# A change to a kernel

A Trainium2 kernel in raw Bass. Each change is traced through the code before it is run; then its result is given, and at the end why.

## The inputs

From the reference program:

~~~python
D_MODEL = 1024
BATCH = 1
SEQ = 512
DEPTH = 1
CHUNK = 64
Q_BLOCK = 128
ROPE_THETA = 500000.0
EPS = 1e-6
NEG = -1e30
MLA_HEADS = 8
MLA_Q_LORA = 384
MLA_KV_LORA = 256
MLA_NOPE = 64
MLA_ROPE = 32
MLA_V = 64
DSA_HEADS = 8
DSA_HEAD_DIM = 64
DSA_ROT = DSA_HEAD_DIM // 4
IDX_HEADS = 8
IDX_DIM = 64
IDX_ROT = IDX_DIM // 4
DSA_TOPK_MAX = 256
N_GROUPS = 8
EXPERTS_PER_GROUP = 4
N_EXPERTS = N_GROUPS * EXPERTS_PER_GROUP
EXPERT_FF = 256
TOPK_IN_GROUP = 2
IN_SIZES = (
    MLA_Q_LORA,
    MLA_KV_LORA,
    MLA_ROPE,
    DSA_HEADS * DSA_HEAD_DIM,
    DSA_HEADS * DSA_HEAD_DIM,
    DSA_HEADS * DSA_HEAD_DIM,
    IDX_HEADS * IDX_DIM,
    IDX_DIM,
    IDX_HEADS,
    D_MODEL,
    D_MODEL,
)
IN_WIDTH = sum(IN_SIZES)
MEM_LEN = 256
HEAD_DIM = 64
SB_HEADS = 8
SB_WIDTH = SB_HEADS * HEAD_DIM
DIL_CONFIG = ((128, 1), (512, 4), (2048, 16))
N_DIL_GROUPS = 3
DIL_HEADS_PER_GROUP = 4
DIL_HEADS = N_DIL_GROUPS * DIL_HEADS_PER_GROUP
DIL_WIDTH = DIL_HEADS * HEAD_DIM
def setup_inputs(seed=0):
    out = dict(first_inputs(seed))
    for name, value in second_inputs(seed + 1).items():
        if name != "x":
            out[name + "_2"] = value
    return out
def setup_inputs(seed=0):
    import zlib
    import numpy as np
    out = dict(_drawn_inputs(seed))
    spreads = {}
    factors = {'mla_q_norm_g': 4.127,
     'mla_kv_norm_g': 3.608,
     'b_router_group': 4.617,
     'b_router_expert': 5.729,
     'g_mix_2': 5.387,
     'g_mem_2': 8.0,
     'g_q_dil_2': 8.0,
     'g_k_dil_2': 8.0,
     'g_q_mem_2': 8.0,
     'g_k_mem_2': 8.0,
     'b_gate_2': 8.0,
     'g_ffn_2': 41.086}
    for name, (base, spread) in spreads.items():
        noise = np.random.default_rng([zlib.crc32(name.encode()), seed]).standard_normal(out[name].shape)
        drawn = base * np.exp(spread * noise) if base else spread * noise
        out[name] = __import__('jax').numpy.asarray(drawn.astype(out[name].dtype))
    for name, factor in factors.items():
        out[name] = (out[name] * factor).astype(out[name].dtype)
    return out
~~~

## The kernel

This version passes the check below. Parts that the changes do not touch are left out, as marked.

~~~python
from contextlib import ExitStack
import numpy as np
import concourse.bass as bass
from concourse import mybir
F32 = mybir.dt.float32
F32R = mybir.dt.float32r
U32 = mybir.dt.uint32
I32 = mybir.dt.int32
ALU = mybir.AluOpType
ACT = mybir.ActivationFunctionType
AX = mybir.AxisListType
EPS = 1e-6
NEG = -1e30
CONST = {}
# ... lines 15 to 19 left out
    _at += _w
NCONST = -(-_at // 8) * 8
# ... lines 22 to 28 stand in the diff
def constants():
    f = np.float32
    c = np.zeros((128, NCONST), f)
    def put(name, a):
        o, w = CONST[name]
        c[:a.shape[0], o:o + w] = a.reshape(a.shape[0], w)
# ... lines 35 to 43 left out
    for name, rot in (("a", 32), ("b", 16)):
        half = rot // 2
        inv = f(500000.0) ** (-np.arange(half, dtype=f) * f(2.0) / f(rot))
        ang = np.arange(512, dtype=f)[:, None] * inv.astype(f)[None, :]
        co, si = np.cos(ang).astype(f), np.sin(ang).astype(f)
        co = np.stack([co, co], 1).reshape(4, 128, rot).transpose(1, 0, 2)
# ... lines 50 to 56 stand in the diff
        b = -(slopes[h] * gap.astype(f))
        bd[:, 256 * h:256 * h + 256] = np.where((gap >= 0) & (gap <= 128), b, f(NEG))
    gap = p[:, None] - p[None, :]
    for h in range(4):
        bd[:, 1024 + 128 * h:1152 + 128 * h] = np.where(gap >= 0, -(slopes[4 + h] * (gap * 4).astype(f)), f(NEG))
# ... lines 62 to 71 left out
def lay(i):
# ... lines 73 to 78 left out
    cq, ckv, kr, qb, kb, vb, qi, ki, wi, ga, gb = np.split(
# ... lines 80 to 114 left out
    consts, bd = constants()
    def put(name, a, rows):
        o, w = GAIN[name]
        g[:, o:o + w] = np.broadcast_to(a[None, :], (128, w)) if rows else a.reshape(w, 128).T
    for name, key in (("mix", "norm_mix_g"), ("ffn", "norm_ffn_g"), ("mix2", "g_mix_2"), ("mem2", "g_mem_2"),
                      ("ffn2", "g_ffn_2"), ("bg2", "b_gate_2"), ("cq", "mla_q_norm_g"), ("ckv", "mla_kv_norm_g")):
# ... lines 121 to 127 stand in the diff
    return {"wup": np.ascontiguousarray(wup).reshape(4096, 4096), "wdn": np.ascontiguousarray(wdn).reshape(4096, 2048),
            "x": i["x"][0], "mem": i["mem_2"][0], "weights": weights, "u": np.ascontiguousarray(u),
            "un": i["peer_u_2"][0], "vn": i["peer_v_2"][0], "grow": np.ascontiguousarray(np.broadcast_to(i["g_ffn_2"][0], (128, 1024))),
            "frow": np.ascontiguousarray(np.broadcast_to(i["norm_ffn_g"][0], (128, 1024))), "gains": g, "consts": consts, "bd": bd}, sizes
class Signal:
    def __init__(self, sem, base):
        self.sem, self.value, self.base = sem, base, base
    def __call__(self, count):
        return self.sem, self.base + count
    def up(self, by):
        self.value += by
        return self.sem, by
class Own:
    def __init__(self, sem):
        self.sem, self.n = sem, 0
# ... lines 143 to 146 left out
def r(a):
    return a.bitcast(F32R)
def span(k, w=128):
    return slice(w * k, w * k + w)
def program(nc, d, out, sizes):
    ctx = ExitStack()
    with ctx:
        def sb(name, shape, c, dt=F32):
            t = c.enter_context(nc.sbuf_tensor(name, shape, dt))
            return t[(slice(None),) * len(shape)]
# ... lines 157 to 163 left out
        def sem(name, new=False):
            if new or not spare:
                s = Signal(ctx.enter_context(nc.semaphore(name)), 0)
            else:
                s = spare.pop(0)
            if not new:
                taken.append(s)
            return s
# ... lines 172 to 174 left out
        def sems(names, new=False):
            return [sem(n, new) for n in names.split()]
        bank = [ctx.enter_context(nc.psum_tensor(f"bank{k}", [128, 512], F32))[:, :] for k in range(8)]
        C = sb("C", [128, NCONST], ctx)
        X, XC = sb2("X", [128, 4, 1024], ctx)
        HTh = XC.rearrange("p b (k n) -> p (b k) n", k=2)
        G = sb("G", [128, NGAIN], ctx)
        cc = lambda n: C[:, CONST[n][0]:CONST[n][0] + CONST[n][1]]
        gg = lambda n: G[:, GAIN[n][0]:GAIN[n][0] + GAIN[n][1]]
        ident = cc("ident")
        vs, as_ = Own(sem("dve_step").sem), Own(sem("act_step").sem)
# ... lines 186 to 189 left out
        NS = 3
# ... lines 191 to 215 left out
        def act_inverse_root(e, o, v):
            k = as_(e.activation(o, v, ACT.Ln))
            e.wait_ge(as_.sem, k)
            return e.activation(o, o, ACT.Exp, scale=-0.5)
# ... lines 220 to 231 left out
        def warm(e, times, bk, w=512):
# ... lines 233 to 238 left out
                self.ss, self.o, self.v, self.t = (sb(n + tag, [128, 4], c) for n in ("ss", "rt", "va", "tm"))
# ... lines 240 to 288 left out
        class Attention:
# ... lines 290 to 339 left out
            def dve(self, e, step):
# ... lines 341 to 354 left out
                if 0 <= n < self.n and n % 2:
# ... lines 356 to 359 left out
                    kn = self.keys(i)
                    e.tensor_copy(self.PT[n % len(self.PT)][:, 0:kn], self.banks[1][:, 0:kn]).then_inc(*self.keptV.up(1))
                n = step - 1
                if 0 <= n < self.n:
                    i, h = self.unit(n)
                    kn = self.keys(i)
# ... lines 366 to 375 left out
            def act(self, e, step):
# ... lines 377 to 383 left out
                if 0 <= n < self.n and n % 2 == 0:
# ... lines 385 to 388 left out
                    kn = self.keys(i)
                    e.activation(self.PT[n % len(self.PT)][:, 0:kn], self.banks[1][:, 0:kn], ACT.Copy).then_inc(*self.keptA.up(1))
                n = step - 1
                if 0 <= n < self.n:
                    i, h = self.unit(n)
                    kn = self.keys(i)
# ... lines 395 to 398 left out
                    e.activation(p, p if self.bias else self.banks[0][:, 0:kn], ACT.Exp, bias=self.NM[:, n:n + 1],
                                 scale=-1.0 if self.bias else self.scale, accum_out=self.RS[:, n:n + 1]).then_inc(*self.powered.up(1))
# ... lines 401 to 405 left out
        with ExitStack() as c0:
# ... lines 407 to 442 left out
            with ExitStack() as c1:
# ... lines 444 to 446 left out
                BI = sb("BI", [128, 4, 512], c1)
# ... lines 448 to 452 left out
                RH = [nc.alloc_sbuf_tensor_at(f"RH{n}", [128, 4096], F32, offset=at)[:, :] for n, at in enumerate((kaT_at, qaT_at))]
# ... lines 454 to 457 left out
                WB, sq, kiN = BI[:, 0, :], va[:, 0, 0:384], va[:, 1, :].rearrange("p (b f) -> p b f", b=4)
# ... lines 459 to 461 left out
                ss, rt, va_, tm = (sb(n, [128, 8], c2) for n in ("ssc", "rtc", "vac", "tmc"))
# ... lines 463 to 478 left out
                def act_quarter(e, t, j):
                    raw, hi, lo = quarter(t, j)
# ... lines 481 to 485 left out
                def dve_quarter(e, t, j):
                    raw, hi, lo = quarter(t, j)
# ... lines 488 to 493 left out
                def index_units(step):
                    lo, hi = (upto(s) + 2 if upto(s) else 0 for s in (step - 1, step))
# ... lines 496 to 509 left out
                def dve_index(e, j):
                    b, part = divmod(j, 16)
                    i = b + 1
                    kn = 128 * i + 128
# ... lines 514 to 537 left out
                with nc.Block() as block:
# ... lines 539 to 542 left out
                    def _(e):
                        for step in range(45):
                            n = step
                            if n < 40:
# ... lines 547 to 555 left out
                                if t < 6:
                                    hi, lo = RH[t % 2], W2[t % NS][1]
# ... lines 558 to 924 left out
        with ExitStack() as c0:
# ... lines 926 to 1144 left out
            SECOND = [(W2[0][0], UP[1][1], W2[0][1]), (W2[1][0], UP[0][1], W2[1][1]), (W2[2][0], WVH, W2[2][1]), (WM, UP[1][1], WMr)]
            stage = DN[0][0].rearrange("p (b n) -> p b n", b=4)
            FREE[21], FREE[22], FREE[23] = q_mm(4), q_mm(8), q_mm(12)
            JW = [[nc.alloc_sbuf_tensor_at(f"J{n}{s}", [128, 3072], F32, offset=w_at + 24576 * s + 12288 * (n == "h"))[:, :] for n in ("w", "h", "l")] for s in range(2)]
# ... lines 1149 to 1153 left out
            def act_job(e, t, part):
                if part == 0:
                    wait_weight(e, t)
                    if t >= 26:
                        e.wait_ge(*j_mm(4 * (t - 26) + 4))
                c = span(part, sizes[t] // 2)
                e.activation(r(JW[t % 2][1][:, c]), JW[t % 2][0][:, c], ACT.Copy).then_inc(*jw_hi.up(1))
            def dve_job(e, t, part):
                c = span(part, sizes[t] // 2)
                e.wait_ge(*jw_hi(2 * (t - 24) + part + 1))
                e.tensor_tensor(r(JW[t % 2][2][:, c]), JW[t % 2][0][:, c], JW[t % 2][1][:, c], ALU.subtract).then_inc(*jw_lo.up(1))
            def act_second(e, g):
                raw, hi, lo = SECOND[g]
# ... lines 1167 to 1173 left out
            def dve_second(e, g):
                raw, hi, lo = SECOND[g]
# ... lines 1176 to 1212 left out
            def pe_first_products(e):
# ... lines 1214 to 1216 left out
                for u in range(8):
                    g, j = divmod(u, 4)
                    e.wait_ge(*qw_lo(2 * g + 2))
                    hi, lo = (x.rearrange("p (k n) -> p k n", k=8) for x in SECOND[g][1:])
# ... lines 1221 to 1227 left out
                for u in range(8, 16):
# ... lines 1229 to 1231 left out
                    hi, lo = SECOND[g][1:]
# ... lines 1233 to 1252 left out
            with nc.Block() as block:
# ... lines 1254 to 1366 left out
                def _(e):
# ... lines 1368 to 1397 left out
                    for u in range(0, 16, 2):
# ... lines 1399 to 1404 left out
                        dst, scale = second_out(u)
                        e.activation(dst, bank[u % 8], ACT.Copy, scale=scale).then_inc(*q_keptA.up(1))
                @block.vector
                def _(e):
# ... lines 1409 to 1431 left out
                    for tb in range(4):
# ... lines 1433 to 1435 left out
                        e.tensor_tensor(XN[:, tb, 0:1024], X[:, tb, :], gg("final"), ALU.mult).then_inc(*f_gain.up(1))
                    dve_two_norms(e)
                    for u in range(1, 16, 2):
# ... lines 1439 to 1444 left out
                        dst, scale = second_out(u)
                        e.tensor_scalar(dst, bank[u % 8], scale, None, ALU.mult).then_inc(*q_keptV.up(1))
        release()
        with ExitStack() as c0:
# ... lines 1449 to 1453 left out
            dqT = sb("dqT", [128, 6, 512], ca)
            dkT = sb("dkT", [128, 6, 512], ca)
# ... lines 1456 to 1463 left out
            def dve_squares(e, sq, ss, var, src, width, used, inc):
                if used[1]:
                    e.wait_ge(*used)
                k = vs(e.tensor_tensor(sq, src, src, ALU.mult))
                e.wait_ge(vs.sem, k)
# ... lines 1469 to 1482 stand in the diff
                for name in ("sqT_", "skT_", "svT_"):
                    sb(name, [128, 4, 512], c1)
                Z = [sb(f"Z{n}", [128, 512], c1) for n in range(4)] + [oTm[:, n, :] for n in (0, 1)]
                A1 = [sb(f"A1{n}", [128, 512], c1) for n in range(2)] + [oTm[:, 2, :]]
# ... lines 1487 to 1500 stand in the diff
                        i = n // 8
                        e.wait_ge(*s_rows(i + 1))
                        for j in range(4):
                            f = e.transpose(bank[2 + i % 2][:, span(j)], ON[:, span(j)], ident)
                        f.then_inc(*s_flip.up(1))
# ... lines 1506 to 1514 stand in the diff
                            f = e.matmul(bank[2 + i % 2][:, span(h, 64)], PT[n % 2][:, span(j)], svs[:, j, span(h, 64)], start=j == 0, stop=j == i)
                        f.then_inc(*s_value.up(1))
                    n = step - 5
# ... lines 1518 to 1529 stand in the diff
                        i, h = divmod(n, 8)
                        kn = 128 * i + 128
                        if n:
                            e.wait_ge(*s_mask(n))
                        e.matmul(bank[0][:, 0:kn], qT[hd(h), h // 2, span(i)], kT[hd(h), h // 2, 0:kn], start=True, stop=True).then_inc(*s_score.up(1))
                def act_stick(e, step):
# ... lines 1536 to 1548 left out
                    if 0 <= n < 32 and n % 2 == 0:
                        kn = 128 * (n // 8) + 128
# ... lines 1551 to 1557 stand in the diff
                        e.wait_ge(*s_sum(n + 1))
                        z = Z[n % 6][:, 0:kn]
                        e.activation(z, z, ACT.Exp).then_inc(*s_power.up(1))
                    n = step - 2
                    if 0 <= n < 32:
                        kn = 128 * (n // 8) + 128
                        e.wait_ge(*s_mask(n + 1))
                        if n >= 3:
                            e.wait_ge(*s_sum(n - 2))
                        z, a = Z[n % 6][:, 0:kn], A1[n % 3][:, 0:kn]
                        k = as_(e.activation(a, z, ACT.Abs))
                        e.wait_ge(as_.sem, k)
                        k = as_(e.activation(a, a, ACT.Exp, scale=-1.0))
# ... lines 1571 to 1583 stand in the diff
                        z, a, p = Z[n % 6][:, 0:kn], A1[n % 3][:, 0:kn], SPL[n % 2][:, 0:kn]
                        e.wait_ge(*s_keep(n + 1))
                        k = vs(e.scalar_tensor_tensor(a, z, 0.0, a, ALU.max, ALU.add))
                        if n >= 2:
                            e.wait_ge(*s_sum(n - 1))
                        e.wait_ge(vs.sem, k)
# ... lines 1590 to 1602 stand in the diff
                    g, b = divmod(u - 16, 4)
                    return 28 + g, 256, lambda x, k: x[:, k, :] if g == 2 else cols(x[:, k, :], g, b)
                FREE[28] = FREE[29] = FREE[30] = j_mm(28)
                def pe_jobs(e, step):
                    u = step
                    if u < 28:
                        t, w, lhs = job(u)
                        hi, lo = JW[t % 2][1:]
                        if u >= 2:
                            e.wait_ge(*j_out(u - 1))
                        if u >= 24:
                            e.wait_ge(*j_cols(u - 23))
                        xh, xl = (HPh, HPl) if u >= 24 else (HTh, HTl)
                        bk = bank[4 + u % 2][:, 0:w]
                        for k in range(8):
# ... lines 1618 to 1620 left out
                            e.matmul(bk, r(lhs(xl, k)), r(hi[:, c]), start=k == 0, stop=False)
# ... lines 1622 to 1670 stand in the diff
                        if b:
                            e.wait_ge(*j_mm(u))
                        for x, o in ((HTh, HPh), (HTl, HPl)):
# ... lines 1674 to 1690 stand in the diff
                        for t in range(26, 31):
# ... lines 1692 to 1710 left out
            with ExitStack() as c1:
                oTg = sb("oTg", [128, 3, 2, 512], c1)
                BD = sb("BD", [128, 2048], c1)
# ... lines 1714 to 1717 left out
                Pd = [sb(f"Pd{n}", [128, 256], c1) for n in range(3)]
                PTd = [sb(f"PTd{n}", [128, 256], c1) for n in range(2)]
                OG = [sb(f"OG{n}", [128, 256], c1) for n in range(2)]
                mv = ME[:, 0, :].rearrange("p (b n) -> p b n", b=2)
                mkT = ME[:, 1, :].rearrange("p (h t) -> p h t", h=4)
                LT, MM = dqT[0:4, 0:3, :], dqT[0:4, 3, :]
                msq = [MT[:, 4 * b:4 * b + 4, :].rearrange("p a b -> p (a b)") for b in range(2)]
                MS = [oTm[:, 2, :], oTm[:, 3, :], oTd[:, 0, :], oTd[:, 1, :]]
                sq = oTm[:, 0, :].rearrange("p (h f) -> p h f", h=4)
                sm, rm, vm, tm = (sb(n, [128, 2], c1) for n in ("sm2", "rm2", "vm2", "tmm2"))
                ss, va_, rt, th = (sb(n, [128, 4], c1) for n in ("ssm", "vam", "rtm", "thm"))
                (bd_in, me_in, k_sq, k_var, k_root, k_rows, k_turn, k_kept, k_mm, k_out, k_hvar, k_hroot, k_norm, k_flip, k_store) = sems(
                    "bd_in me_in k_sq k_var k_root k_rows k_turn k_kept k_mm k_out k_hvar k_hroot k_norm k_flip k_store")
                mq_in = [sem(f"mq_in{n}") for n in range(4)]
                x_ln, x_ls, x_flip, x_lt, x_off, x_exp, x_w, x_sel, x_mix = sems("x_ln x_ls x_flip x_lt x_off x_exp x_w x_sel x_mix")
                class Dilated(Attention):
                    def store(self, e, i, bk):
                        g, b = divmod(i, 4)
                        for j in range(2):
                            src = bk[:, span(j)]
                            f = e.activation(cols(oTg[:, g, j, :], g, b), src.rearrange("p (r l) -> p r l", r=4) if g == 2 else src, ACT.Copy)
# ... lines 1739 to 1742 left out
                def d_k(i, h):
                    g, b = divmod(i, 4)
                    a = dkT[hd(h), 2 * g + h // 2, :]
                    return a[:, 128 * max(b - 1, 0):128 * b + 128] if g == 0 else cols(a, g % 2, b)
                def d_bias(i, h):
                    g, b = divmod(i, 4)
                    if g == 0:
# ... lines 1750 to 1762 stand in the diff
                            for b in range(2):
                                if k == 0:
                                    e.wait_ge(*k_rows(b + 1))
                                i = e.transpose(bank[4 + k // 2][:, 256 * (k % 2) + 128 * b:256 * (k % 2) + 128 * b + 128], ME[:, b, span(k)], ident)
                            if k % 2:
                                i.then_inc(*k_turn.up(1))
                    p = step - JOB0
                    if 0 <= p < 4:
                        t = 31 + p // 2
                        wait_weight(e, t)
                        if p == 0:
                            e.wait_ge(*k_kept(4))
                        if p >= 2:
                            e.wait_ge(*k_out(p - 1))
                        for k in range(8):
                            i = e.matmul(bank[4 + p % 2], MT[:, k, span(p % 2)], weight(t)[:, span(k, 512)], start=k == 0, stop=k == 7)
                        i.then_inc(*k_mm.up(1))
                    u = step - NORM0 - 2
                    if 0 <= u < 6:
                        e.wait_ge(*k_norm(u + 1))
                        if u == 0:
                            e.wait_ge(*k_kept(4))
                        if u >= 2:
                            e.wait_ge(*k_store(u - 1))
                        for j in range(4):
                            i = e.transpose(bank[6 + u % 2][:, span(j)], MS[u % 4][:, span(j)], ident)
                        i.then_inc(*k_flip.up(1))
                    if step == ATT0:
                        e.wait_ge(*k_store(6))
                        e.wait_ge(*k_out(4))
# ... lines 1793 to 1799 stand in the diff
                        e.wait_ge(*k_var(1))
                        act_inverse_root(e, rm, vm).then_inc(*k_root.up(1))
                    if step == TURN:
                        for k in range(8):
                            if k % 2 == 0:
                                e.wait_ge(*k_turn(k // 2 + 1))
                            i = e.activation(MT[:, k, :], bank[4 + k // 2][:, span(k % 2, 256)], ACT.Copy, scale=gg("mem2")[:, k:k + 1])
                            if k % 2:
                                i.then_inc(*k_kept.up(1))
                    u = step - NORM0 - 2
# ... lines 1810 to 1816 stand in the diff
                        if u:
                            e.wait_ge(*k_norm(u))
                        act_inverse_root(e, rt, va_).then_inc(*k_hroot.up(1))
                    p = step - JOB0 - 1
                    if 0 <= p < 4:
                        e.wait_ge(*k_mm(p + 1))
                        if p < 2:
                            e.wait_ge(*k_flip(p + 1))
                        e.activation(MS[p] if p < 2 else mv[:, p % 2, :], bank[4 + p % 2], ACT.Copy).then_inc(*k_out.up(1))
# ... lines 1826 to 1832 stand in the diff
                        dve_newton(e, rm, vm, tm, True)
                        for b in range(2):
                            e.tensor_scalar(ME[:, b, :], ME[:, b, :], rm[:, b:b + 1], None, ALU.mult).then_inc(*k_rows.up(1))
# ... lines 1836 to 1842 stand in the diff
                            e.wait_ge(*mq_in[u](16))
                        else:
                            e.wait_ge(*k_out(u - 3))
                        dve_squares(e, sq, ss, va_, MS[u % 4].rearrange("p (h f) -> p h f", h=4), 128, k_norm(u), k_hvar)
                    if step >= ATT0:
                        att_m.dve(e, step - ATT0)
                def pe_mix(e):
# ... lines 1850 to 1856 left out
                    for u in range(6):
# ... lines 1858 to 1860 left out
                        e.matmul(bank[u % 4], cc("sel")[0:4, span(j)], LT[:, g, :], start=True, stop=True).then_inc(*x_sel.up(1))
# ... lines 1862 to 1866 left out
                def dve_mix(e):
                    e.wait_ge(*x_ln(1))
                    e.tensor_tensor(LS.rearrange("p i h -> p (i h)"), att_d.RI, att_d.NM, ALU.subtract).then_inc(*x_ls.up(1))
                    for g in range(3):
                        e.wait_ge(*x_flip(g + 1))
                        for b in range(4):
                            src = bank[g][0:4, span(b)]
# ... lines 1874 to 1887 left out
                    for u in range(6):
                        j, g = divmod(u, 3)
                        e.wait_ge(*x_sel(u + 1))
                        dst = oTd[:, j, :] if g == 0 else oTg[:, g, j, :]
                        e.tensor_tensor(dst, oTg[:, g, j, :], bank[u % 4], ALU.mult).then_inc(*x_mix.up(1))
# ... lines 1893 to 1895 left out
                            e.wait_ge(vs.sem, k)
# ... lines 1897 to 1903 stand in the diff
                        load_weights(e, 36)
# ... lines 1905 to 1911 left out
                    def _(e):
# ... lines 1913 to 1915 left out
                            att_d.act(e, step)
                        act_mix(e)
                    @block.vector
                    def _(e):
                        e.wait_ge(*bd_in(16))
                        for step in range(att_d.steps()):
                            dve_memory(e, step)
                            att_d.dve(e, step)
                        dve_mix(e)
            ca.close()
            release()
            with ExitStack() as c1:
                g2 = Gates(c1, "2", lambda m: 33 + 2 * m, (49, 50), [(oTs, 4, lambda m: (34 + 2 * m, 0)), (oTd, 2, lambda m: (34 + 2 * m, 512)),
                                                                     (oTm, 4, lambda m: (34 + 2 * m, 768))], 384, gg("bg2"), x_in=48)
                with nc.Block() as block:
                    @block.sync
                    def _(e):
                        load_weights(e, 51)
                        e.wait_ge(*g2.gated(24))
                        e.dma_start(X, d["xs"].rearrange("(b p) n -> p b n", p=128)).then_inc(*in_x.up(16))
# ... lines 1936 to 1940 left out
        WD, AD = d["wspill"], d["aspill"]
        TW, NT3, NC = 32, 384, 12
        with ExitStack() as c0:
# ... lines 1944 to 1952 left out
            HH_, HL_ = (sb(n, [128, 8, 512], cu) for n in ("HTh", "HTl"))
# ... lines 1954 to 1956 left out
            r_used, r_gelu, r_gate, r_ids, g_in, g_mul = sems("r_used r_gelu r_gate r_ids g_in g_mul")
            u_in, v_in = [sem(f"u_in{n}") for n in range(3)], [sem(f"v_in{n}") for n in range(2)]
            ld, ws_done, ga_done = sem("ld"), [sem(f"ws_done{n}") for n in range(2)], [sem(f"ga_done{n}") for n in range(4)]
            f_hi, f_lo, f_mm, f_gelu = sems("f_hi f_lo f_mm f_gelu")
# ... lines 1961 to 1966 left out
            def act_u(e, n):
# ... lines 1968 to 1970 left out
                e.activation(r(UH[n % 2][1]), UR[n % 3][0], ACT.Copy).then_inc(*f_hi.up(1))
            def dve_u(e, n):
                e.wait_ge(*f_hi(n + 1))
                e.tensor_tensor(r(UR[n % 3][1]), UR[n % 3][0], UH[n % 2][1], ALU.subtract).then_inc(*f_lo.up(1))
            def pe_first(e, q, bk, prior):
# ... lines 1976 to 1988 stand in the diff
                LIST += [("v", s), ("u", s + 32)]
# ... lines 1990 to 1996 left out
            def dve_row(e, q):
# ... lines 1998 to 2006 left out
                else:
                    e.wait_ge(*r_used(q))
                    e.scalar_tensor_tensor(X[:, 3, :], RG[q % RR], DG[:, s:s + 1], X[:, 3, :], ALU.mult, ALU.add).then_inc(*r_used.up(1))
# ... lines 2010 to 2015 left out
            ORDER = [30, 31] + list(range(30))
# ... lines 2017 to 2019 left out
            g_prod, g_hi, g_lo, v_hi, v_lo, y_mm, y_add = sems("g_prod g_hi g_lo v_hi v_lo y_mm y_add")
            ww_in, a_in = [sem(f"ww_in{n}") for n in range(2)], [sem(f"a_in{n}") for n in range(2)]
            def load_w(e, k):
                if k >= 2:
                    e.wait_ge(*g_prod(k - 1))
                src = WD[:, :, span(ORDER[k], 4 * TW)].rearrange("c p f -> p c f")
# ... lines 2026 to 2062 left out
            with ExitStack() as cx:
# ... lines 2064 to 2290 left out
                def act_first(e, q):
# ... lines 2292 to 2294 left out
                    if q >= 120:
                        if q >= 124:
                            e.wait_ge(*ga_done[q % 4](16 * 30))
                        e.activation(AV[q // 4 - 30][:, q % 4, :], bank[place(q)][:, 0:NT3], ACT.Gelu).then_inc(*f_gelu.up(1))
# ... lines 2299 to 2301 left out
                    e.activation(GA[q % 4], bank[place(q)][:, 0:NT3], ACT.Gelu).then_inc(*f_gelu.up(1))
# ... lines 2303 to 2305 left out
                y_sum = sem("y_sum", True)
# ... lines 2307 to 2314 stand in the diff
                    if n == 1:
                        e.wait_ge(*f_gelu(126))
                        e.wait_ge(*c_ia(3))
# ... lines 2318 to 2326 stand in the diff
                        i.then_inc(*y_mm.up(1))
# ... lines 2328 to 2513 left out
~~~

## The check

Each version is built for the chip and then run in the instruction-level simulator with its race detector on. The run must end, and the outputs must be finite and agree with the reference within bounds. A version can fail by a data race, a semaphore race, a deadlock, NaN or inf, wrong values, a read of memory that it has not written, or a refusal by the build. The simulator fills memory that was never written with NaN and refuses most reads of bytes that still belong to an earlier tile.

## Change 1, to the kernel above

~~~diff
--- before.py
+++ after.py
@@ -22,7 +22,7 @@
 GAIN = {}
 _at = 0
 for _name, _w in (("mix", 8), ("ffn", 8), ("mix2", 8), ("mem2", 8), ("ffn2", 8), ("bg2", 24), ("cq", 3),
-                  ("ckv", 2), ("final", 1024), ("qd", 64), ("kd", 64), ("qm", 128), ("km", 128), ("br", 40)):
+                  ("ckv", 2), ("qd", 1), ("kd", 1), ("qm", 1), ("km", 1), ("final", 1024), ("br", 40)):
     GAIN[_name] = (_at, _w)
     _at += _w
 NGAIN = -(-_at // 8) * 8
@@ -50,7 +50,7 @@
         si = np.stack([-si, si], 1).reshape(4, 128, rot).transpose(1, 0, 2)
         put("cos" + name, np.ascontiguousarray(co))
         put("sin" + name, np.ascontiguousarray(si))
-    slopes = np.exp2(f(-8.0) * np.arange(1, 13, dtype=f) / f(12)).astype(f)
+    slopes = f(8.0) * np.exp2(f(-8.0) * np.arange(1, 13, dtype=f) / f(12)).astype(f)
     bd = np.zeros((128, 2048), f)
     gap = p[:, None] - (np.arange(256)[None, :] - 128)
     for h in range(4):
@@ -121,7 +121,7 @@
         put(name, i[key][0], False)
     put("final", i["final_norm_g"], True)
     for name, key in (("qd", "g_q_dil_2"), ("kd", "g_k_dil_2"), ("qm", "g_q_mem_2"), ("km", "g_k_mem_2")):
-        put(name, i[key][0], True)
+        put(name, np.tile(i[key][0], 128 // i[key][0].size), False)
     put("br", np.concatenate([i["b_router_group"][0], i["b_router_expert"][0]]), True)
     wup = np.concatenate([i["w_gate"][0], i["w_up"][0]], 2).reshape(32, 8, 128, 512).transpose(0, 2, 1, 3)
     wdn = i["w_down"][0].reshape(32, 2, 128, 1024).transpose(0, 2, 1, 3)
@@ -1469,14 +1469,9 @@
                 k = vs(e.tensor_reduce(ss, sq, AX.X, ALU.add))
                 e.wait_ge(vs.sem, k)
                 e.tensor_scalar(var, ss, 1.0 / width, EPS, ALU.mult, ALU.add).then_inc(*inc.up(1))
-            def dve_headnorm(e, src, heads, width, gain, scale, o, var, t):
+            def dve_headnorm(e, src, heads, width, o, var, t):
                 dve_newton(e, o, var, t, True)
-                k = vs(e.tensor_tensor(src, src, o.unsqueeze(2).to_broadcast([128, heads, width]), ALU.mult))
-                e.wait_ge(vs.sem, k)
-                g = gg(gain).unsqueeze(1).to_broadcast([128, heads, width])
-                if scale is not None:
-                    return e.scalar_tensor_tensor(src, src, scale, g, ALU.mult, ALU.mult)
-                return e.tensor_tensor(src, src, g, ALU.mult)
+                return e.tensor_tensor(src, src, o.unsqueeze(2).to_broadcast([128, heads, width]), ALU.mult)
             with ExitStack() as c1:
                 assert nc.sbuf_base == second_at + 57344
                 sb("gap", [128, 16], c1)
@@ -1487,14 +1482,16 @@
                 SPL = [sb(f"SPL{n}", [128, 512], c1) for n in range(2)]
                 PT = [sb(f"PTs{n}", [128, 512], c1) for n in range(2)]
                 ON = oTm[:, 3, :]
-                SV = [sb(f"SV{n}", [128, 384], c1) for n in range(4)]
-                sq = sb("sqh", [128, 6, 64], c1)
-                ss, va_, rt, tm = (sb(n, [128, 6], c1) for n in ("ssh", "vah", "rth", "tmh"))
+                SV = [sb(f"SV{n}", [128, 384], c1) for n in range(5)]
+                sq = [sb(f"sqh{n}", [128, 384], c1) for n in range(2)]
+                ss, tm = (sb(n, [128, 6], c1) for n in ("ssh", "tmh"))
+                va_, rt = ([sb(f"{x}{n}", [128, 6], c1) for n in range(2)] for x in ("vah", "rth"))
                 HPh = nc.alloc_sbuf_tensor_at("HPh", [128, 8, 128], F32, offset=oTd_at)[:, :, :]
                 HPl = sb("HPl", [128, 8, 128], c1)
                 (s_score, s_mask, s_abs, s_keep, s_sum, s_power, s_turn, s_ptA, s_ptV, s_value, s_rows, s_flip, s_out) = sems(
                     "s_score s_mask s_abs s_keep s_sum s_power s_turn s_ptA s_ptV s_value s_rows s_flip s_out")
-                j_out, j_var, j_root, j_norm, j_turn, j_keepA, j_cols = sems("j_out j_var j_root j_norm j_turn j_keepA j_cols")
+                j_sq, j_out, j_var, j_root, j_norm, j_turn, j_keep, j_cols = sems("j_sq j_out j_var j_root j_norm j_turn j_keep j_cols")
+                TB = (bank[1], bank[7])
                 def pe_stick(e, step):
                     n = step - 8
                     if 0 <= n < 32 and n % 8 == 7:
@@ -1506,9 +1503,7 @@
                     n = step - 7
                     if 0 <= n < 32:
                         i, h = divmod(n, 8)
-                        e.wait_ge(*s_ptA(n // 2 + 1))
-                        if n:
-                            e.wait_ge(*s_ptV((n + 1) // 2))
+                        e.wait_ge(*(s_ptV if n % 2 else s_ptA)(n // 2 + 1))
                         if h == 0 and i >= 2:
                             e.wait_ge(*s_out(i - 1))
                         for j in range(i + 1):
@@ -1518,12 +1513,10 @@
                     if 0 <= n < 32:
                         i, h = divmod(n, 8)
                         e.wait_ge(*s_power(n + 1))
-                        if n:
-                            e.wait_ge(*s_ptA((n - 1) // 2 + 1))
                         if n >= 2:
-                            e.wait_ge(*s_ptV(n // 2))
+                            e.wait_ge(*(s_ptV if n % 2 else s_ptA)(n // 2))
                         for j in range(i + 1):
-                            f = e.transpose(bank[1][:, span(j)], Z[n % 6][:, span(j)], ident)
+                            f = e.transpose(TB[n % 2][:, span(j)], Z[n % 6][:, span(j)], ident)
                         f.then_inc(*s_turn.up(1))
                     n = step
                     if n < 32:
@@ -1551,7 +1544,7 @@
                         e.wait_ge(*s_turn(n + 1))
                         if n >= 2:
                             e.wait_ge(*s_value(n - 1))
-                        e.activation(PT[n % 2][:, 0:kn], bank[1][:, 0:kn], ACT.Copy).then_inc(*s_ptA.up(1))
+                        e.activation(PT[n % 2][:, 0:kn], TB[0][:, 0:kn], ACT.Copy).then_inc(*s_ptA.up(1))
                     n = step - 4
                     if 0 <= n < 32:
                         kn = 128 * (n // 8) + 128
@@ -1571,13 +1564,20 @@
                         e.wait_ge(as_.sem, k)
                         e.activation(a, a, ACT.Ln, bias=1.0).then_inc(*s_keep.up(1))
                 def dve_stick(e, step):
+                    n = step - 1
+                    if 0 <= n < 32:
+                        kn = 128 * (n // 8) + 128
+                        e.wait_ge(*s_score(n + 1))
+                        if n >= 6:
+                            e.wait_ge(*s_turn(n - 5))
+                        e.tensor_tensor(Z[n % 6][:, 0:kn], bank[0][:, 0:kn], cc("bs")[:, 512 - kn:512], ALU.add).then_inc(*s_mask.up(1))
                     n = step - 6
                     if 0 <= n < 32 and n % 2:
                         kn = 128 * (n // 8) + 128
                         e.wait_ge(*s_turn(n + 1))
                         if n >= 2:
                             e.wait_ge(*s_value(n - 1))
-                        e.tensor_copy(PT[n % 2][:, 0:kn], bank[1][:, 0:kn]).then_inc(*s_ptV.up(1))
+                        e.tensor_copy(PT[n % 2][:, 0:kn], TB[1][:, 0:kn]).then_inc(*s_ptV.up(1))
                     n = step - 3
                     if 0 <= n < 32:
                         kn = 128 * (n // 8) + 128
@@ -1590,13 +1590,6 @@
                         k = vs(e.tensor_tensor_scan(p[:, ::-1], a[:, ::-1], a[:, ::-1], 0.0, ALU.add, ALU.bypass))
                         e.wait_ge(vs.sem, k)
                         e.tensor_tensor(z, z, p, ALU.subtract).then_inc(*s_sum.up(1))
-                    n = step - 1
-                    if 0 <= n < 32:
-                        kn = 128 * (n // 8) + 128
-                        e.wait_ge(*s_score(n + 1))
-                        if n >= 6:
-                            e.wait_ge(*s_turn(n - 5))
-                        e.tensor_tensor(Z[n % 6][:, 0:kn], bank[0][:, 0:kn], cc("bs")[:, 512 - kn:512], ALU.add).then_inc(*s_mask.up(1))
                 def job(u):
                     if u < 16:
                         return 24 + u // 4, 384, lambda x, k: x[:, k, span(u % 4)]
@@ -1622,49 +1615,54 @@
                             e.matmul(bk, r(lhs(xh, k)), r(lo[:, c]), start=False, stop=False)
                             i = e.matmul(bk, r(lhs(xh, k)), r(hi[:, c]), start=False, stop=k == 7)
                         i.then_inc(*j_mm.up(1))
-                    n = step - 4
+                    n = step - 5
                     if 0 <= n < 16:
                         e.wait_ge(*j_norm(n + 1))
-                        if n >= 2:
-                            e.wait_ge(*j_keepA(n - 1))
+                        if n:
+                            e.wait_ge(*j_keep(n))
                         for j in range(3):
-                            i = e.transpose(bank[6 + n % 2][:, span(j)], SV[n % 4][:, span(j)], ident)
+                            i = e.transpose(bank[6][:, span(j)], SV[n % 5][:, span(j)], ident)
                         i.then_inc(*j_turn.up(1))
                 def act_jobs(e, step):
-                    n = step - 4
+                    n = step - 3
+                    if 0 <= n < 16:
+                        e.wait_ge(*j_var(n + 1))
+                        if n >= 2:
+                            e.wait_ge(*j_norm(n - 1))
+                        act_inverse_root(e, rt[n % 2], va_[n % 2]).then_inc(*j_root.up(1))
+                    n = step - 6
                     if 0 <= n < 16:
                         g, tb = divmod(n, 4)
-                        dst, b, j0 = (dqT, dkT)[g // 2], bank[6 + n % 2], 3 * (g % 2)
+                        dst, gain, j0 = (dqT, dkT)[g // 2], gg(("qd", "kd")[g // 2]), 3 * (g % 2)
                         e.wait_ge(*j_turn(n + 1))
                         if j0 == 0:
-                            e.activation(dst[:, 0:3, span(tb)], b[:, 0:384].rearrange("p (k t) -> p k t", k=3), ACT.Copy).then_inc(*j_keepA.up(1))
+                            e.activation(dst[:, 0:3, span(tb)], bank[6][:, 0:384].rearrange("p (k t) -> p k t", k=3), ACT.Copy, scale=gain).then_inc(*j_keep.up(1))
                         else:
-                            e.activation(dst[:, 3, span(tb)], b[:, 0:128], ACT.Copy)
+                            e.activation(dst[:, 3, span(tb)], bank[6][:, 0:128], ACT.Copy, scale=gain)
                             for j in (1, 2):
-                                src = b[:, span(j)].rearrange("p (l b r) -> p b r l", b=4, r=4)
+                                src = bank[6][:, span(j)].rearrange("p (l b r) -> p b r l", b=4, r=4)
                                 o = dst[:, 3 + j, :].rearrange("p (b r l) -> p b r l", b=4, r=4)[:, :, :, 8 * tb:8 * tb + 8]
-                                i = e.activation(o, src, ACT.Copy)
-                            i.then_inc(*j_keepA.up(1))
-                    n = step - 2
-                    if 0 <= n < 16:
-                        e.wait_ge(*j_var(n + 1))
-                        if n:
-                            e.wait_ge(*j_norm(n))
-                        act_inverse_root(e, rt, va_).then_inc(*j_root.up(1))
+                                i = e.activation(o, src, ACT.Copy, scale=gain)
+                            i.then_inc(*j_keep.up(1))
                     u = step - 1
                     if 0 <= u < 28:
                         t, w, _ = job(u)
                         e.wait_ge(*j_mm(u + 1))
                         if u < 16:
-                            dst = SV[u % 4]
-                            if u >= 4:
-                                e.wait_ge(*j_turn(u - 3))
+                            if u >= 2:
+                                e.wait_ge(*j_var(u - 1))
+                            e.activation(sq[u % 2], bank[4 + u % 2][:, 0:w], ACT.Square).then_inc(*j_sq.up(1))
+                            dst = SV[u % 5]
+                            if u >= 5:
+                                e.wait_ge(*j_turn(u - 4))
                         else:
                             dst = dvN[:, (u - 16) // 4, u % 4, :]
                         e.activation(dst, bank[4 + u % 2][:, 0:w], ACT.Copy).then_inc(*j_out.up(1))
-                    if step < 24 and step % 4 >= 2:
-                        act_job(e, 25 + step // 4, step % 2)
+                    if step < 24 and step % 4 in (1, 2):
+                        act_job(e, 25 + step // 4, step % 4 - 1)
                 def dve_jobs(e, step):
+                    if step < 24 and step % 4 in (2, 3):
+                        dve_job(e, 25 + step // 4, step % 4 - 2)
                     u = step
                     if 24 <= u < 28:
                         b = u - 24
@@ -1674,17 +1672,17 @@
                             src = x.rearrange("p k (l b r) -> p b k r l", b=4, r=4)[:, b]
                             i = e.tensor_copy(r(o.rearrange("p k (r l) -> p k r l", r=4)), src)
                         i.then_inc(*j_cols.up(1))
-                    n = step - 3
+                    n = step - 4
                     if 0 <= n < 16:
                         e.wait_ge(*j_root(n + 1))
-                        g = n // 8
-                        dve_headnorm(e, SV[n % 4].rearrange("p (h f) -> p h f", h=6), 6, 64, ("qd", "kd")[g], (0.125, None)[g], rt, va_, tm).then_inc(*j_norm.up(1))
+                        e.wait_ge(*j_out(n + 1))
+                        dve_headnorm(e, SV[n % 5].rearrange("p (h f) -> p h f", h=6), 6, 64, rt[n % 2], va_[n % 2], tm).then_inc(*j_norm.up(1))
                     n = step - 2
                     if 0 <= n < 16:
-                        e.wait_ge(*j_out(n + 1))
-                        dve_squares(e, sq, ss, va_, SV[n % 4].rearrange("p (h f) -> p h f", h=6), 64, j_norm(n), j_var)
-                    if step < 24 and step % 4 >= 2:
-                        dve_job(e, 25 + step // 4, step % 2)
+                        e.wait_ge(*j_sq(n + 1))
+                        k = vs(e.tensor_reduce(ss, sq[n % 2].rearrange("p (h f) -> p h f", h=6), AX.X, ALU.add))
+                        e.wait_ge(vs.sem, k)
+                        e.tensor_scalar(va_[n % 2], ss, 1.0 / 64, EPS, ALU.mult, ALU.add).then_inc(*j_var.up(1))
                 with nc.Block() as block:
                     @block.sync
                     def _(e):
@@ -1750,13 +1748,13 @@
                         return BD[:, 256 * h + (0 if b else 128):256 * h + 256]
                     return BD[:, 512 + 512 * g + 128 * h:640 + 512 * g + 128 * h]
                 att_d = Dilated(c1, "d", bank[0:4], 12, 4, d_q, d_k, lambda i, h, j: dvN[:, i // 4, (max(i - 1, 0) + j) if i < 4 else i % 4, span(h, 64)],
-                                lambda i: 256 if 0 < i < 4 else 128, d_bias, 1.0, 64, Pd, PTd, OG, None)
+                                lambda i: 256 if 0 < i < 4 else 128, d_bias, 0.125, 64, Pd, PTd, OG, None)
                 mt2 = MT.rearrange("p k n -> p (k n)")
                 att_m = Attention(c1, "m", bank[4:8], 4, 4, lambda i, h: mqT[:, h, span(i)], lambda i, h: mkT[:, h, :],
                                   lambda i, h, j: mv[:, j, span(h)], lambda i: 256, None, float(128 ** -0.5), 128,
                                   [mt2[:, span(n, 256)] for n in range(3)], [mt2[:, span(n, 256)] for n in (3, 4)], [mt2[:, 1536:2048]], oTm)
                 FREE[31], FREE[32] = k_mm(2), k_mm(4)
-                TURN, JOB0, NORM0, ATT0 = 3, 4, 2, 10
+                SUMS, TURN, JOB0, NORM0, ATT0 = 4, 6, 7, 5, 13
                 def pe_memory(e, step):
                     if step == TURN:
                         for k in range(8):
@@ -1793,7 +1791,7 @@
                     if step >= ATT0:
                         att_m.pe(e, step - ATT0)
                 def act_memory(e, step):
-                    if step == 1:
+                    if step == SUMS:
                         e.wait_ge(*me_in(16))
                         for b in range(2):
                             e.activation(msq[b], ME[:, b, :], ACT.Square, accum_out=sm[:, b:b + 1]).then_inc(*k_sq.up(1))
@@ -1810,7 +1808,7 @@
                     if 0 <= u < 6:
                         e.wait_ge(*k_flip(u + 1))
                         dst = mqT[:, :, span(u)] if u < 4 else mkT[:, :, span(u % 2)]
-                        e.activation(dst, bank[6 + u % 2].rearrange("p (k t) -> p k t", k=4), ACT.Copy).then_inc(*k_store.up(1))
+                        e.activation(dst, bank[6 + u % 2].rearrange("p (k t) -> p k t", k=4), ACT.Copy, scale=gg("qm" if u < 4 else "km")).then_inc(*k_store.up(1))
                     u = step - NORM0
                     if 0 <= u < 6:
                         e.wait_ge(*k_hvar(u + 1))
@@ -1826,7 +1824,7 @@
                     if step >= ATT0:
                         att_m.act(e, step - ATT0)
                 def dve_memory(e, step):
-                    if step == 1:
+                    if step == SUMS:
                         e.wait_ge(*k_sq(2))
                         e.tensor_scalar(vm, sm, 1.0 / 1024, EPS, ALU.mult, ALU.add).then_inc(*k_var.up(1))
                         e.wait_ge(*k_root(1))
@@ -1836,7 +1834,7 @@
                     u = step - NORM0 - 1
                     if 0 <= u < 6:
                         e.wait_ge(*k_hroot(u + 1))
-                        dve_headnorm(e, MS[u % 4].rearrange("p (h f) -> p h f", h=4), 4, 128, "km" if u >= 4 else "qm", None, rt, va_, th).then_inc(*k_norm.up(1))
+                        dve_headnorm(e, MS[u % 4].rearrange("p (h f) -> p h f", h=4), 4, 128, rt, va_, th).then_inc(*k_norm.up(1))
                     u = step - NORM0
                     if 0 <= u < 6:
                         if u < 4:
@@ -1897,7 +1895,8 @@
                 with nc.Block() as block:
                     @block.sync
                     def _(e):
-                        e.dma_start(BD, d["bd"]).then_inc(*bd_in.up(16))
+                        for n in range(2):
+                            e.dma_start(BD[:, span(n, 1024)], d["bd"][:, span(n, 1024)]).then_inc(*bd_in.up(16))
                         e.dma_start(ME, d["mem"].rearrange("(b p) n -> p b n", p=128)).then_inc(*me_in.up(16))
                         for tb in range(4):
                             e.dma_start(MS[tb], d["mqs"][span(tb), :]).then_inc(*mq_in[tb].up(16))
@@ -1976,13 +1975,15 @@
                 n, j = divmod(q, 2)
                 bk = bk[:, 0:NT3]
                 hi, lo = v28(UH[n % 2][1])[:, j], v28(UR[n % 3][1])[:, j]
-                e.wait_ge(*f_lo(n + 1))
+                e.wait_ge(*f_hi(n + 1))
                 if prior >= 0:
                     e.wait_ge(*f_gelu(prior + 1))
                 for k in range(8):
-                    e.matmul(bk, r(lo[:, k, :]), r(HH_[:, k, 0:NT3]), start=k == 0, stop=False)
-                    e.matmul(bk, r(hi[:, k, :]), r(HL_[:, k, 0:NT3]), start=False, stop=False)
-                    i = e.matmul(bk, r(hi[:, k, :]), r(HH_[:, k, 0:NT3]), start=False, stop=k == 7)
+                    e.matmul(bk, r(hi[:, k, :]), r(HL_[:, k, 0:NT3]), start=k == 0, stop=False)
+                    e.matmul(bk, r(hi[:, k, :]), r(HH_[:, k, 0:NT3]), start=False, stop=False)
+                e.wait_ge(*f_lo(n + 1))
+                for k in range(8):
+                    i = e.matmul(bk, r(lo[:, k, :]), r(HH_[:, k, 0:NT3]), start=False, stop=k == 7)
                 i.then_inc(*f_mm.up(1))
             LIST = [("u", s) for s in range(32)]
             for s in range(96):
@@ -2307,8 +2308,8 @@
                 def pe_second(e, n):
                     g, c = n // 2, span(n % 2, 512)
                     gh, gl, vh, vl = GH[g % 2], GL[g % 2], VH[n % 3], VR[g % 2][1][:, :, c]
-                    e.wait_ge(*g_lo(g + 1))
-                    e.wait_ge(*v_lo(n + 1))
+                    e.wait_ge(*g_hi(g + 1))
+                    e.wait_ge(*v_hi(n + 1))
                     if n == 0:
                         e.wait_ge(*f_gelu(125))
                         e.wait_ge(*o_copy(96))
@@ -2318,9 +2319,15 @@
                     for tb in range(3):
                         t, bk = span(tb), bank[2 * tb + n % 2]
                         for a in range(4):
-                            e.matmul(bk, r(gl[:, a, t]), r(vh[:, a, :]), start=g == 0 and a == 0, stop=False)
-                            e.matmul(bk, r(gh[:, a, t]), r(vl[:, a, :]), start=False, stop=False)
-                            i = e.matmul(bk, r(gh[:, a, t]), r(vh[:, a, :]), start=False, stop=g == 31 and a == 3)
+                            e.matmul(bk, r(gh[:, a, t]), r(vh[:, a, :]), start=g == 0 and a == 0, stop=False)
+                        if tb == 0:
+                            e.wait_ge(*g_lo(g + 1))
+                        for a in range(4):
+                            e.matmul(bk, r(gl[:, a, t]), r(vh[:, a, :]), start=False, stop=False)
+                        if tb == 0:
+                            e.wait_ge(*v_lo(n + 1))
+                        for a in range(4):
+                            i = e.matmul(bk, r(gh[:, a, t]), r(vl[:, a, :]), start=False, stop=g == 31 and a == 3)
                         if g == 31:
                             i.then_inc(*y_sum.up(1))
                     if g < 31:
~~~

### Trace

1. Hunks in order.
- `GAIN`: qd, kd, qm, km shrink to one column, tiled to 128 rows.
- `slopes` times 8; `att_d` scale 1.0 to 0.125.
- `dve_headnorm` loses gain and scale.
- `SV` 5 slots; `sq`, `va_`, `rt` doubled; new `j_sq`; `TB = (bank[1], bank[7])`.
- `pe_stick` waits cut to one parity; the mask block moves to the head of `dve_stick`.
- Job transposes use `bank[6]` only; `act_jobs` gains a Square and `scale=gain`; `act_job` steps shift and the `dve_job` call moves to the head of `dve_jobs`.
- `SUMS, TURN, JOB0, NORM0, ATT0 = 4, 6, 7, 5, 13`; gain at the `k_store` copy.
- `BD` loaded by two DMAs on `bd_in`.
- `pe_first`, `pe_second` reorder matmuls and waits.

2. Gains. After the transpose of `SV[:, span(j)]`, partition p is feature p mod 64 of one of two heads, so `np.tile(g, 2)` fits; for memory heads width 128 tiles once. `a.reshape(1,128).T` is [128,1], an SBUF fp32 pointer scale, as with `gg("mem2")[:, k:k + 1]`. `g // 2` picks qd for n 0..7, kd for 8..15, equal to the old `n // 8`. The indices agree.

3. Scale. Old logits: 0.125·qk + b. New: 0.125·(qk + 8b), provided the scale multiplies after the bias add. The Exp uses `scale=-1.0 if self.bias`, so the scale enters in the DVE part, lines 366 to 375, left out. The third bias block (lines 62 to 71) is left out too. Nothing is concluded from them.

4. Stick banks. Even n uses bank 1 with `s_ptA`, odd n bank 7 with `s_ptV`. Transpose n must follow copy n-2: n=2 waits `s_ptA(1)` (copy 0), n=3 `s_ptV(1)` (copy 1), n=31 `s_ptV(15)` (copy 29). Value matmul n waits count n//2+1: n=0 `s_ptA(1)`, n=31 `s_ptV(16)`. `PT` reuse stays under `s_value(n - 1)`. Is bank 7 free? Job transposes left it for `bank[6]`; jobs use 4 and 5, stick 0, 2, 3. No second writer in the printed lines.

5. Mask block moved. At DVE step s it waits `s_score(s)` (PE step s-1) and `s_turn(s-6)` (transpose s-7, PE step s-2). `Z[n % 6]` was last read by transpose n-6, which `s_turn(n - 5)` covers. Both waits point to earlier steps.

6. Job pipeline, item n: matmul PE n, Square and Copy ACT n+1, reduce DVE n+2, root ACT n+3, norm DVE n+4, transpose PE n+5, keep ACT n+6.
- `sq[u % 2]`: rewrite at u=2 waits `j_var(1)`, raised after reduce 0. It comes from DVE step u, earlier than ACT step u+1.
- `va_[n % 2]`: var n is written at DVE step n+2, in the same step as headnorm n-2, which stands first and waited `j_root(n - 1)`. That orders the Ln read of `va_` for n-2. Newton's own read is followed by `vs` waits before the var write.
- `rt[n % 2]`: root 2 waits `j_norm(1)`, root 15 `j_norm(14)`: headnorm n-2 done.
- `SV[u % 5]`: u=5 waits `j_turn(1)`, transpose 0 at PE step 5; ACT is at step 6. u=15 waits `j_turn(11)`.
- `bank[6]`: transpose n waits `j_keep(n)`, keep n-1 at ACT step n+5, which waits only `j_turn(n)` from PE step n+4. `act_jobs` emits it after the root block, whose waits come from DVE step n+4. No cycle.
- Bank 4/5: PE waits `j_out(u - 1)`, raised by the Copy that follows the Square on the same ScalarE queue; both only read the bank.
The headnorm's extra `j_out(n + 1)` orders the `SV` write. This part closes.

7. Weight halves. `act_job(t, part)` for t=25+k runs at ACT steps 4k+1, 4k+2; for t≥26 part 0 waits `j_mm(4 * (t - 26) + 4)` = `j_mm(4k)`, PE step 4k-1. `dve_job` at 4k+2, 4k+3 waits `jw_hi` from one step earlier; increments stay in order. t=30 is at steps 21, 22 and 22, 23, all below 24.

8. Memory steps. `k_var` at step 4, `k_root` block printed but for the body of `dve_newton`, `k_rows` DVE 4, TURN 6, JOB0 7. PE u=0 at step 7 waits `k_kept(4)` (ACT 6) and `k_norm(1)` (DVE 6). Copy p=0 at ACT 8 waits `k_flip(1)` (PE 7). DVE squares u=4 at step 9 waits `k_out(1)`. All offsets among TURN, JOB0, NORM0, ATT0 moved by the same 3, so the relations hold.

9. `BD` load. New lines:
`for n in range(2): e.dma_start(BD[:, span(n, 1024)], ...).then_inc(*bd_in.up(16))`.
Both DMAs are issued back to back with no wait, so `bd_in` rises to 32. The only printed consumer, unchanged and outside the diff, is the vector block's `e.wait_ge(*bd_in(16))`. `Signal.__call__` gives base+16, a fixed count. Can 16 be reached without either half complete? The Trainium skill, DMA: Bandwidth & Descriptors, states that each participating engine posts its own +1, that HWDGE completion is not FIFO per issuing engine, and that with two DMAs in flight on one semaphore the later one's early completions can fill the count while the earlier data is stale. So 16 can be met by DMA 0, by DMA 1, or by a mix. The wait is met by different increments.

10. What follows that wait. `d_bias` for g=0 reads columns 0..1023 (units i 0..3); for g=1 `512 + 512 * g + 128 * h` gives 1024..1535, for g=2 1536..2047, the second half. `dve_memory` and `d_bias` hold no wait for `bd_in(32)`; the vector block is printed whole with the single wait. The generic `Attention.dve` is partly left out, but `bd_in` is not among the arguments passed to `Dilated`. The wait for `bd_in(16)` alone does not order the reads of the second half at unit i=4 after DMA 1. The ambiguous wait executes as the first vector instruction of the block, before any `BD` read.

11. `pe_first`. First loop reads hi, `HL_`, `HH_` after `f_hi(n + 1)`; lo is read after `f_lo(n + 1)`. `start=k == 0` remains on the first matmul; `f_mm` is raised by the last, and matmuls complete in order. The DVE reads of hi are covered as `f_mm` still implies `f_lo`.

12. `pe_second`. gh·vh follows `g_hi`, `v_hi`; gl follows `g_lo` and vl follows `v_lo` at tb=0, ahead of tb 1, 2. Whether `g_hi`, `v_hi` count once per g and per n is in lines left out. The start flag is on the first matmul of each bank.

13. Space. Second `sq` and fifth `SV` add 2×1536 bytes plus small tiles; `G` shrinks by about 380 columns, 1520 bytes, moving relative offsets together. The total cannot be formed.

14. Weighing. Steps 4 to 8, 11 and 12 close on printed waits. The fault is step 9: two in-flight DMAs share `bd_in` while the wait asks for 16 of 32. It exists on every schedule and is met before the second-half read of step 10. The forecast is a semaphore race on `bd_in`.

Verdict before the run: it fails with a semaphore race (chance of passing: 14 in 100).

### Result

The version failed with a semaphore race.

~~~text
SemaphoreRace: DVE (I-12845) waits for semaphore $118 r_out >= 67, which can be met by SP (I-11657) (incremented it to 67) and also by SP (I-11658) (incremented it to 83): on hardware the wait may pass after either.
~~~

## Trying a fix

Step 9 found this fault. `bd_in` reuses the semaphore named `r_out`, with base 51: 67 is `bd_in(16)`, and SP's I-11657 and I-11658, the two `BD` halves, raise it to 67 and 83. The vector wait must ask for both loads, `bd_in(32)`.

~~~diff
--- before.py
+++ after.py
@@ -1917,5 +1917,5 @@
                     @block.vector
                     def _(e):
-                        e.wait_ge(*bd_in(16))
+                        e.wait_ge(*bd_in(32))
                         for step in range(att_d.steps()):
                             dve_memory(e, step)
~~~

The wait becomes 83, which only the full increments of both loads can reach, so it is unambiguous and also covers the second half of `BD` before any bias read. Both loads are issued at the head of the sync block without depending on DVE, so no cycle arises, and no space is added. The remaining risk is a later fault, chiefly the split waits of `pe_first` and `pe_second`, whose `g_hi` and `v_hi` counts rest on left-out lines. Chance of passing: 80 in 100.

The patched version passed the check.

The run passed, which confirms that `bd_in(32)` closes the reported wait and puts both halves ahead of every `BD` read; the patched version was not run on a chip. It orders more than the reads need, though no more than the single load did before the change: columns 1024 to 2047 are first read at unit i=4, so with a semaphore of its own the second load could be waited for there. The two-DMA load stays. The forecast said that its remaining risk rested on left-out lines.

## Why change 1 failed

Where equal loads raise one semaphore and the waiter does not yet know them complete, a wait for at least a count is safe only if each increment it does not count is ordered after the wait, or after the increments it does count. Two loads in flight give neither order. The Trainium skill, DMA: Bandwidth & Descriptors, supplies the reason: engines finish independently, so the later load can fill the count while part of the earlier is stale. Before the change, one load alone fed `bd_in`.

The trace in hindsight. Step 9 decided it and holds. Step 10's second point, the reads of columns 1024 to 2047 that `bd_in(16)` alone does not order, is answered in the patched version by the same `bd_in(32)` at the head of the vector block.

Step 13 left out the rounding of `NGAIN` to a multiple of 8: it falls from 1520 to 1144, which is 376 columns or 1504 bytes, and this has no part in the failure. Step 14 claimed too much when it said that steps 8 and 12 close on printed waits: step 8 met a call of `dve_newton`, whose body is unprinted, and step 12 had left the counts of `g_hi` and `v_hi` open.

Steps 3, 8, 10 and 12 rested partly on left-out lines, and step 6 on the unprinted `dve_newton`. The patched version keeps those hunks and passes, which settles the space at the build, and the scale and the `g_hi` and `v_hi` counts in the simulator only, and for no hunk alone.

To carry over. When one DMA is split into several that are in flight together, find every wait on its semaphore: a wait for 16 no longer names a transfer, so each piece needs its own semaphore, or the wait must ask for the full total before any read. Otherwise the later piece must be issued only after the wait, or after the earlier piece has completed.
